# A change to a kernel

A Trainium2 kernel in raw Bass for eight cores. Each change is traced through the code before it is run; then its result is given, and at the end why.

## The inputs

From the reference program:

~~~python
D_MODEL = 1024
BATCH = 1
SEQ = 1024
DEPTH = 1
N_HEADS_A = 16
N_KV_A = 2
HEAD_DIM_A = 64
GROUP_A = N_HEADS_A // N_KV_A
CMP_BLOCK = 32
CMP_STRIDE = 16
CMP_HIDDEN = 128
SEL_BLOCK = 64
SEL_TOPK = 16
WINDOW = 512
Q_BLOCK = 128
N_HEADS_R = 4
KEY_DIM_R = 128
VAL_DIM_R = 256
RET_CHUNK = 128
D_FF = ((8 * D_MODEL + 767) // 768) * 256
ROPE_THETA = 10000.0
EPS = 1e-6
NEG = -1e30
BIG = 1e9
W_Q_A = N_HEADS_A * HEAD_DIM_A
W_KV_A = 3 * 2 * N_KV_A * HEAD_DIM_A
W_G_A = 3 * N_HEADS_A
W_Q_R = N_HEADS_R * KEY_DIM_R
W_K_R = N_HEADS_R * KEY_DIM_R
W_V_R = N_HEADS_R * VAL_DIM_R
W_G_R = N_HEADS_R * VAL_DIM_R
W_MERGE = 2 * D_MODEL
IN_WIDTHS = (W_Q_A, W_KV_A, W_G_A, W_Q_R, W_K_R, W_V_R, W_G_R, W_MERGE)
IN_SPLITS = tuple(int(v) for v in np.cumsum(IN_WIDTHS)[:-1])
N_IN = sum(IN_WIDTHS)
kernel_name = "nsa_retention_gated_hybrid_block"
_drawn_inputs = setup_inputs
def setup_inputs(seed: int = 0) -> dict:
    key = jax.random.key(seed)
    ks = jax.random.split(key, 20)
    f32 = jnp.float32
    L = DEPTH
    nrm = lambda k, shape, s: jax.random.normal(k, shape, f32) * s
    gain = lambda k: 1.0 + 0.1 * jax.random.normal(k, (L, D_MODEL), f32)
    cmp_in = CMP_BLOCK * HEAD_DIM_A
    return {
        "x": jax.random.normal(ks[0], (BATCH, SEQ, D_MODEL), f32),
        "g_pre_mix": gain(ks[1]),
        "w_in": nrm(ks[2], (L, D_MODEL, N_IN), D_MODEL ** -0.5),
        "cmp_pos_k": nrm(ks[3], (L, CMP_BLOCK, HEAD_DIM_A), 0.1),
        "cmp_w1_k": nrm(ks[4], (L, cmp_in, CMP_HIDDEN), cmp_in ** -0.5),
        "cmp_w2_k": nrm(ks[5], (L, CMP_HIDDEN, HEAD_DIM_A), CMP_HIDDEN ** -0.5),
        "cmp_pos_v": nrm(ks[6], (L, CMP_BLOCK, HEAD_DIM_A), 0.1),
        "cmp_w1_v": nrm(ks[7], (L, cmp_in, CMP_HIDDEN), cmp_in ** -0.5),
        "cmp_w2_v": nrm(ks[8], (L, CMP_HIDDEN, HEAD_DIM_A), CMP_HIDDEN ** -0.5),
        "w_branch_a": nrm(ks[9], (L, N_HEADS_A * HEAD_DIM_A, D_MODEL), (N_HEADS_A * HEAD_DIM_A) ** -0.5),
        "w_branch_b": nrm(ks[10], (L, N_HEADS_R * VAL_DIM_R, D_MODEL), (N_HEADS_R * VAL_DIM_R) ** -0.5),
        "w_out": nrm(ks[11], (L, D_MODEL, D_MODEL), D_MODEL ** -0.5),
        "g_post_mix": gain(ks[12]),
        "g_pre_ffn": gain(ks[13]),
        "w_ffn_gate": nrm(ks[14], (L, D_MODEL, D_FF), D_MODEL ** -0.5),
        "w_ffn_up": nrm(ks[15], (L, D_MODEL, D_FF), D_MODEL ** -0.5),
        "w_ffn_down": nrm(ks[16], (L, D_FF, D_MODEL), D_FF ** -0.5),
        "g_post_ffn": gain(ks[17]),
    }
def setup_inputs(seed=0):
    import zlib
    import numpy as np
    out = dict(_drawn_inputs(seed))
    spreads = {}
    factors = {'cmp_pos_k': 8.0}
    for name, (base, spread) in spreads.items():
        noise = np.random.default_rng([zlib.crc32(name.encode()), seed]).standard_normal(out[name].shape)
        drawn = base * np.exp(spread * noise) if base else spread * noise
        out[name] = __import__('jax').numpy.asarray(drawn.astype(out[name].dtype))
    for name, factor in factors.items():
        out[name] = (out[name] * factor).astype(out[name].dtype)
    return out
~~~

## The kernel

This version passes the check below. Parts that the changes do not touch are left out, as marked.

~~~python
from contextlib import ExitStack
import concourse.bass as bass
# ... lines 3 to 8 stand in the diff
P = 128
CORES = 8
S = 1024
D = 1024
KC = D // P
CH = S // P
OWN = CH - 1
WIN0 = OWN - 4
NWIN = CH - WIN0
HALF = 512
DH = 64
KV = 2
HEADS = 16
NCMP = 63
CPITCH = NCMP + 3
RH = 4
# ... lines 25 to 27 left out
EPS = 1e-6
# ... lines 29 to 32 left out
FILLERS = ("gate",) * 2 + ("merge",) * 4 + ("b",) * 2
N_FILL, FIRST_B = len(FILLERS), FILLERS.index("b")
# ... lines 35 to 52 left out
SLOT_USE = [SLOT[:b + 1].count(SLOT[b]) for b in range(NB)]
# ... lines 54 to 65 left out
def layer(nc, xt_d, x_d, w_d, const_d, rope_d, pad_d, gain_d, out_d):
    with ExitStack() as ctx:
        def sem(name):
            return ctx.enter_context(nc.semaphore(name))
        def tile(scope, name, shape, dt=F32):
            return scope.enter_context(nc.sbuf_tensor(name, [P, *shape], dt))
        def weight_slots(scope, name, n):
            place = ExitStack()
            raw = tile(place, f"w_raw_{name}", [n, BLOCK])
            place.close()
            return [(raw[:, i, :], lo[:, i, :], hi[:, i, :]) for lo in [tile(scope, f"w_lo_{name}", [n, BLOCK], FR)]
                    for hi in [tile(scope, f"w_hi_{name}", [n, BLOCK], FR)] for i in range(n)]
        slots = weight_slots(ctx, "ring", 4)
        const = tile(ctx, "const_table", [N_CONST])
# ... lines 80 to 86 stand in the diff
        ident = const[:, C_ID:C_ID + P]
        scb = ExitStack()
        G = tile(scb, "ret_state_pre", [KC, RH * P])
        xh1 = tile(scb, "x_T_hi_odd", [KC, P], FR)
        xl1 = tile(scb, "x_T_lo_odd", [KC, P], FR)
        sck = ExitStack()
        wsel, ysum = tile(sck, "sel_weight_T", [2, P]), tile(sck, "att_y_parts", [2 * P])
        sck.close()
        kodd = tile(scb, "ret_k_odd", [RH * P])
        vs = tile(scb, "sel_v_rows", [CH, P])
        scv = ExitStack()
        vcr = tile(scv, "cmp_v_rows", [CH, P])
        rows = tile(scv, "k_rows", [CH, 2 * P])
# ... lines 100 to 119 left out
        mlog = tile(sc2, "merge_gates", [2 * D])
        pth = [tile(sc2, "probs_T_hi_even", [2, HALF], FR)]
# ... lines 122 to 134 left out
        qt = tile(sc2b, "q_rope_part", [HALF])
# ... lines 136 to 152 left out
        pth.append(tile(sc3, "probs_T_hi_odd", [2, HALF], FR))
        ptl = [tile(sc3, f"probs_T_lo_{i}", [2, HALF], FR) for i in ("even", "odd")]
# ... lines 155 to 166 left out
        glog = tile(scg, "ret_gate", [D])
# ... lines 168 to 202 left out
        block = ctx.enter_context(nc.Block())
# ... lines 204 to 226 left out
        def half_split_act(act, b, half):
            if half == 0:
                act.wait_ge(raw_loaded[SLOT[b]], 16 * SLOT_USE[b])
            at = slice(half * BLOCK // 2, (half + 1) * BLOCK // 2)
# ... lines 231 to 245 left out
        def half_split_pool(pool, b, half):
            if half == 0:
                wait_hi(pool, b)
            at = slice(half * BLOCK // 2, (half + 1) * BLOCK // 2)
# ... lines 250 to 266 left out
        def project_pe(pe, out, xh, xl, b, n, per, k0=0, k1=KC, wait=True, count=True):
            for k in range(k0, k1):
# ... lines 269 to 274 left out
                at = slice(r * n, (r + 1) * n)
                mm = matmul3(out, xh[:, k, :], xl[:, k, :], hi[:, at], lo[:, at], k == 0, k == KC - 1)
                if count and r == per - 1:
# ... lines 278 to 283 left out
        aq_scale = sem("att_query_scale")
# ... lines 285 to 294 left out
        def state_pe(pe, c):
            pe.wait_ge(kp_lo, c + 1)
            pe.wait_ge(xs_lo, c + 1)
            for f in range(KC):
# ... lines 299 to 301 left out
                at = slice(f * P, (f + 1) * P)
                matmul3(ps[:, 5 + i % 3, :], xsh[:, at], xsl[:, at], kph[:, c % 2, :], kpl[:, c % 2, :],
                        True, True).then_inc(g_done, 1)
        def first_chunks_pe(pe):
            for b, bank, done in ((B_KR, 3, kr_done), (B_KV, 0, kv_done)):
                for k0, k1 in ((0, 2), (2, 4), (4, KC)):
                    for c in range(2):
                        if b == B_KR and k0 != 2:
                            pe.wait_ge(x_lo, c + 1 if k0 == 0 else x_n(c))
                        mm = project_pe(pe, ps[:, bank + c, :], *x_of(c), b, HALF, 4, k0, k1, wait=c == 0, count=False)
                        if k1 == KC:
                            mm.then_inc(done, 1)
        def stage1_pe(pe):
            first_chunks_pe(pe)
            state_pe(pe, 0)
            for c in range(2, CH):
# ... lines 318 to 320 left out
                project_pe(pe, ps[:, c % 2, :], xh, xl, B_KV, HALF, 4, wait=False, count=False).then_inc(kv_done, 1)
                pe.wait_ge(kr_out, RH * (c - 1))
                project_pe(pe, ps[:, 3 + c % 2, :], xh, xl, B_KR, HALF, 4, wait=False, count=False).then_inc(kr_done, 1)
                if c >= WIN0:
                    if c > WIN0:
                        pe.wait_ge(kw_out, c - WIN0)
                    project_pe(pe, ps[:, 2, 0:2 * P], xh, xl, B_KW, 2 * P, 8, wait=c == WIN0, count=False)\
# ... lines 328 to 331 left out
        def x_part(c, first):
            return slice(0, KC // 2) if first else slice(KC // 2 if c < 2 else 0, KC)
# ... lines 334 to 346 left out
        def x_rms_act(act, c):
            act.wait_ge(x_ms, c + 1)
            nc.scalar.activation(rms[:, c:c + 1], ms[:, c:c + 1], ACT.Sqrt).then_inc(x_rms, 1)
# ... lines 350 to 358 left out
        def values_out_act(act, c):
            act.wait_ge(kv_done, c + 1)
            act.wait_ge(x_rstd, c + 1)
            for dst, at in ((vs, 2 * P), (vcr, 3 * P), (rows, 0)):
                w = 2 * P if dst is rows else P
                done = nc.scalar.activation(dst[:, c, :], ps[:, c % 2, at:at + w], ACT.Copy, scale=rstd[:, c:c + 1])
            done.then_inc(kv_out, 1)
        def keys_out_act(act, c):
# ... lines 367 to 370 left out
            for h in range(RH):
                at = slice(h * P, (h + 1) * P)
                nc.scalar.activation(key_rows(c)[:, at], ps[:, 3 + c % 2, at], ACT.Copy,
                                     scale=kscale[:, c, h:h + 1]).then_inc(kr_out, 1)
        def stage1_act(act):
# ... lines 376 to 398 left out
            for c in range(1, CH):
# ... lines 400 to 407 left out
                if c >= WIN0:
                    act.wait_ge(kw_done, c - WIN0 + 1)
                    nc.scalar.activation(wrows[:, :, c - WIN0, :], ps[:, 2, 0:2 * P].rearrange("p (a n) -> p a n", a=2), ACT.Copy,
                                         scale=rstd[:, c:c + 1]).then_inc(kw_out, 1)
# ... lines 412 to 421 left out
        def x_mean_dve(dve, c):
            col = slice(c, c + 1)
            dve.wait_ge(x_sq, c + 1)
            nc.vector.tensor_scalar(ms[:, col], ss[:, col], 1.0 / D, EPS, ALU.mult, ALU.add).then_inc(x_ms, 1)
        def x_scale_dve(dve, c):
            col = slice(c, c + 1)
            dve.wait_ge(x_rms, c + 1)
            nc.vector.reciprocal(rstd[:, col], rms[:, col]).then_inc(x_rstd, 1)
            dve.wait_ge(x_rstd, c + 1)
            decay = const[:, C_DK + RH * c:C_DK + RH * (c + 1)]
            if c < OWN:
                nc.vector.tensor_scalar(kscale[:, c, :], decay, rstd[:, col], rstd[:, col], ALU.mult, ALU.mult)\
                    .then_inc(x_ks, 1)
            else:
                nc.vector.tensor_scalar(kscale[:, c, :], decay, rstd[:, col], None, ALU.mult).then_inc(x_ks, 1)
                nc.vector.tensor_scalar(aqscale[:], rstd[:, col], ATT_SCALE, None, ALU.mult).then_inc(aq_scale, 1)
        def state_dve(dve, c):
            for f in range(KC):
# ... lines 440 to 442 left out
                if c == 0:
                    nc.vector.tensor_scalar(G[:, f, :], ps[:, 5 + i % 3, :], g, None, ALU.mult).then_inc(g_added, 1)
                else:
                    dve.wait_ge(g_added, i - KC + 1)
                    nc.vector.scalar_tensor_tensor(out=G[:, f, :], in0=ps[:, 5 + i % 3, :], scalar=g, in1=G[:, f, :],
                                                   op0=ALU.mult, op1=ALU.add).then_inc(g_added, 1)
# ... lines 449 to 454 left out
        def stage1_dve(dve):
# ... lines 456 to 461 left out
            first_block(slice(0, BLOCK // 2), first_hi, first_lo)
            x_lo_dve(dve, 1, first=True)
            first_block(slice(BLOCK // 2, BLOCK), block_hi, block_lo)
# ... lines 465 to 487 left out
        def rope_pool(pool, x, part, table, heads, half, done):
# ... lines 489 to 491 left out
            def of(i):
                return table[:, i * half:(i + 1) * half].unsqueeze(1).to_broadcast([P, heads, half])
            tt(p4[:, :, 0, :], x4[:, :, 1, :], of(2), ALU.mult).then_inc(rope_step, 1)
            tt(p4[:, :, 1, :], x4[:, :, 0, :], of(1), ALU.mult).then_inc(rope_step, 1)
# ... lines 496 to 498 left out
            cos = table[:, 0:half].unsqueeze(1).to_broadcast([P, 2 * heads, half])
            tt(x3, x3, cos, ALU.mult).then_inc(rope_step, 1)
            steps[0] += 1
            pool.wait_ge(rope_step, steps[0])
            tt(x, x, part, ALU.add).then_inc(done, 1)
        def x_gain_pool(pool, c, first=False):
# ... lines 505 to 509 left out
            g = const[:, C_GT + k.start:C_GT + k.stop].unsqueeze(2).to_broadcast([P, k.stop - k.start, P])
            nc.gpsimd.tensor_tensor(xt[:, c % 2, k], xt[:, c % 2, k], g, ALU.mult).then_inc(x_gain, 1)
# ... lines 512 to 540 left out
        def stage1_sp(sp):
# ... lines 542 to 547 left out
            for c in range(2):
                at = slice(c * BLOCK // 2, (c + 1) * BLOCK // 2)
# ... lines 550 to 563 left out
                sp.wait_ge(xs_lo, c - 1)
                x_rows(c)
                if c == 2:
                    load_sp(sp, 4)
                    load_sp(sp, 5)
        qa_out, gate_out, qr_out = sem("q_out"), sem("gate_out"), sem("ret_q_out")
        q_roped, qr_roped = sem("q_roped"), sem("ret_q_roped")
        t_done, t_act, t_dve = sem("turned"), sem("turned_act"), sem("turned_dve")
        pads_set, c2_set = sem("pads_set"), sem("stage2_consts_set")
        gs_hi, gs_lo = sem("ret_pre_hi"), sem("ret_pre_lo")
        cmp_pos, cmp_hb, cmp_hid, cmp_kv, cmp_out, cmp_lo = (
            sem("cmp_positions"), sem("cmp_bias"), sem("cmp_hidden"), sem("cmp_kv"), sem("cmp_kv_out"), sem("cmp_k_lo"))
        cmp_up, keys_twice = [sem("cmp_in_k_lower"), sem("cmp_in_v_lower")], sem("keys_twice")
# ... lines 577 to 584 stand in the diff
            return 5 + i % 3
        def turn_pe(pe, i, sources):
            if i < 3:
                pe.wait_ge(g_added, KC * OWN)
            else:
                pe.wait_ge(t_act, i - 2)
                pe.wait_ge(t_dve, i - 2)
            for j, src in enumerate(sources):
                mm = nc.tensor.transpose(ps[:, t_bank(i), j * P:(j + 1) * P], src, ident)
            mm.then_inc(t_done, 1)
        def vr_bank(h):
            return (4, 3, 4, 4)[h]
        def values_pe(pe, h):
# ... lines 598 to 604 left out
            project_pe(pe, ps[:, vr_bank(h), 0:DV], XH, XL, B_VR + h, DV, 8, count=False)
# ... lines 606 to 623 left out
        def inner_pe(pe):
            pe.wait_ge(t_act, T_Q + 1)
            pe.wait_ge(t_dve, T_Q + 1)
            for h in range(RH):
                at = slice(h * P, (h + 1) * P)
                mm = nc.tensor.matmul(ps[:, INNER_BANK, at], kT[:, at], qdT[:, at], start=True, stop=True)
            mm.then_inc(in_done, 1)
        def retention_pe(pe, h):
            at = slice(h * P, (h + 1) * P)
# ... lines 633 to 648 left out
        def stage2_pe(pe):
# ... lines 650 to 653 left out
            for g in range(2):
                pe.wait_ge(kv_out, OWN + g)
                project_pe(pe, ps[:, g, :], XH, XL, B_QA + 2 * g, HALF, 4)
# ... lines 657 to 663 left out
            project_pe(pe, ps[:, 3, :], XH, XL, B_QR, HALF, 4)
# ... lines 665 to 699 left out
        def turned_keys(i):
            if i in (T_KS0, T_KS1):
                return kk, klo, slice((i == T_KS1) * HALF, ((i == T_KS1) + 1) * HALF), HALF
            return (kkw, klw, slice(0, HALF), HALF) if i == T_KW0 else (kkw, klw, slice(HALF, HALF + P), P)
        def turned_keys_act(act, i):
            hi, _, at, w = turned_keys(i)
            act.wait_ge(t_done, i + 1)
            for v in range(KV):
                half = slice(64 * v, 64 * v + 64)
                done = nc.scalar.activation(hi[half, v, at], ps[half, t_bank(i), 0:w], ACT.Copy)
            done.then_inc(t_act, 1)
        def turned_keys_dve(dve, i):
            hi, lo, at, w = turned_keys(i)
            dve.wait_ge(t_act, i + 1)
            for v in range(KV):
                half = slice(64 * v, 64 * v + 64)
# ... lines 716 to 724 left out
        def turned_cmp_act(act, i):
            act.wait_ge(t_done, i + 1)
            nc.scalar.activation(turned_cmp(i)[:, 0], by_offset(i, slice(0, 64)), ACT.Copy).then_inc(t_act, 1)
        def turned_cmp_dve(dve, i):
            dve.wait_ge(t_done, i + 1)
            nc.vector.tensor_copy(turned_cmp(i)[:, 1], by_offset(i, slice(64, 128))).then_inc(t_dve, 1)
# ... lines 731 to 739 left out
        def value_out_act(act, h):
# ... lines 741 to 743 left out
            nc.scalar.activation(vo[:, h % 2, :], ps[:, vr_bank(h), 0:DV], ACT.Copy, scale=rs_own).then_inc(vo_out, 1)
# ... lines 745 to 756 left out
        def stage2_act(act):
# ... lines 758 to 761 left out
            turned_cmp_act(act, T_VC0)
            act.wait_ge(multiplied, n_mult(B_QA + 1))
            act.wait_ge(aq_scale, 1)
            nc.scalar.activation(qrow[:, 0:HALF], ps[:, 0, :], ACT.Copy, scale=aqscale[:]).then_inc(qa_out, 1)
            split_act(act, B_QR)
            act.wait_ge(multiplied, n_mult(B_QA + 3))
            nc.scalar.activation(qrow[:, HALF:D], ps[:, 1, :], ACT.Copy, scale=aqscale[:]).then_inc(qa_out, 1)
            split_act(act, B_QR + 1)
            turned_keys_act(act, T_KS1)
            turned_cmp_act(act, T_KC1)
            turned_cmp_act(act, T_VC1)
            split_act(act, B_VR)
            act.wait_ge(multiplied, n_mult(B_GATE))
# ... lines 775 to 781 stand in the diff
            split_act(act, B_VR + 1)
            turned_keys_act(act, T_KW0)
            turned_keys_act(act, T_KW1)
            act.wait_ge(t_done, T_K + 1)
            nc.scalar.activation(kT[:, 0:256], ps[:, t_bank(T_K), 0:256], ACT.Copy).then_inc(t_act, 1)
            value_out_act(act, 0)
            state_split_act(act, 1)
            split_act(act, B_VR + 2)
            value_out_act(act, 1)
            state_split_act(act, 2)
            hidden_act(act, 0)
            act.wait_ge(t_done, T_Q + 1)
            nc.scalar.activation(qdT[:, 0:256], ps[:, t_bank(T_Q), 0:256], ACT.Copy).then_inc(t_act, 1)
# ... lines 795 to 801 left out
            nc.scalar.activation(gates[:], gates[:], ACT.Exp, scale=-1.0).then_inc(g_exp, 1)
# ... lines 803 to 838 left out
        def stats_dve(dve, h):
            dve.wait_ge(o_out, h + 1)
            nc.vector.bn_stats(bst[:, h, :], ret[:, h, :]).then_inc(bn, 1)
        def stage2_dve(dve):
            for b in range(B_QA + 1, B_GATE + 1):
                split_dve(dve, b)
            turned_keys_dve(dve, T_KS0)
            turned_cmp_dve(dve, T_KC0)
            turned_cmp_dve(dve, T_VC0)
            for t, x in enumerate((kcs, vcs)):
                pos = const[:, C_POS + 16 * t:C_POS + 16 * (t + 1)].rearrange("p (n r) -> p r n", n=2)
                for v in range(KV):
                    spare = x[0:64, v, :].rearrange("p (r e n) -> p r e n", e=2, n=CPITCH)[:, :, :, NCMP + 1:]
                    for e in range(2):
                        done = nc.vector.tensor_copy(spare[:, :, e, :], pos[64 * e:64 * e + 64])
                done.then_inc(cmp_pos, 1)
            split_dve(dve, B_QR)
# ... lines 856 to 861 stand in the diff
            turned_cmp_dve(dve, T_VC1)
            nc.vector.tensor_copy(maskr[:, 0:P], const[:, C_MASK + P:C_MASK + 2 * P]).then_inc(c2_set, 1)
            nc.vector.tensor_copy(maskr[:, P:2 * P], const[:, C_MASK:C_MASK + P]).then_inc(c2_set, 1)
            nc.vector.tensor_copy(maskr[:, 2 * P:], const[:, C_MASK + 2 * P:C_MASK + N_MASK]).then_inc(c2_set, 1)
            nc.vector.tensor_copy(identr[:], ident).then_inc(c2_set, 1)
            state_split_dve(dve, 0)
            split_dve(dve, B_VR + 1)
            turned_keys_dve(dve, T_KW0)
            turned_keys_dve(dve, T_KW1)
            dve.wait_ge(t_act, T_K + 1)
            nc.vector.tensor_copy(kT[:, 256:512], ps[:, t_bank(T_K), 256:512]).then_inc(t_dve, 1)
            state_out_dve(dve, 0)
# ... lines 874 to 883 left out
            nc.vector.tensor_tensor(im[:], ps[:, INNER_BANK, :], const[:, C_DEC:C_DEC + RH * P], ALU.mult).then_inc(im_out, 1)
# ... lines 885 to 897 left out
            nc.vector.tensor_scalar(gates[:], gates[:], 1.0, None, ALU.add).then_inc(g_one, 1)
            dve.wait_ge(g_one, 1)
            nc.vector.reciprocal(gates[:], gates[:]).then_inc(g_inv, 1)
            dve.wait_ge(g_inv, 1)
            nc.vector.tensor_scalar(gates[:, 0:48:3], gates[:, 0:48:3], const[:, C_VALID:C_VALID + 1], None, ALU.mult)\
                .then_inc(g_ok, 1)
            dve.wait_ge(g_ok, 1)
            dve.wait_ge(cmp_out, 2)
            dve.wait_ge(pads_set, 3)
            nc.vector.tensor_tensor(kcl[0:64, :, 0:NCMP], ps[0:64, CMP_BANK, 0:KV * NCMP].rearrange("p (v n) -> p v n", v=KV),
                                    kch[0:64, :, 0:NCMP].bitcast(F32), ALU.subtract).then_inc(cmp_lo, 1)
            nc.vector.tensor_tensor(vC[0:NCMP, :, DH:P], ps[0:NCMP, CMP_BANK, 256:256 + P].rearrange("p (v n) -> p v n", v=KV),
                                    vC[0:NCMP, :, 0:DH].bitcast(F32), ALU.subtract).then_inc(cmp_lo, 1)
            state_out_dve(dve, 3)
            max_dve(dve, 0, 0)
            max_dve(dve, 0, 1)
            weights_dve(dve, 0, 0)
            weights_dve(dve, 0, 1)
            max_dve(dve, 1, 0)
# ... lines 917 to 941 stand in the diff
            pool.wait_ge(qa_out, 1)
            rope_pool(pool, qrow[:, 0:HALF], qt[:], const[:, C_ROPEA:C_ROPEA + 96], 8, 32, q_roped)
            for t, (i, x) in enumerate(((T_KC1, kcs), (T_VC1, vcs))):
                pool.wait_ge(t_act, i + 1)
                pool.wait_ge(t_dve, i + 1)
                pool.wait_ge(cmp_pos, t + 1)
                pool.dma_start(x[64:128, :, 0:15 * CPITCH], x[0:64, :, CPITCH:16 * CPITCH]).then_inc(cmp_up[t], 16)
            pool.wait_ge(q_roped, 1)
            pool.wait_ge(qr_out, RH)
            rope_pool(pool, qrr[:], qt[:], const[:, C_ROPER:C_ROPER + 192], RH, 64, qr_roped)
            pool.wait_ge(qr_roped, 1)
            pool.wait_ge(qa_out, 2)
            pool.wait_ge(gs_lo, 2)
            rope_pool(pool, qrow[:, HALF:D], qt[:], const[:, C_ROPEA:C_ROPEA + 96], 8, 32, q_roped)
# ... lines 956 to 960 left out
            for v in range(KV):
                there, here = slice(64 * (1 - v), 64 * (1 - v) + 64), slice(64 * v, 64 * v + 64)
                for x in (kk, kkw):
                    w = S if x is kk else NWIN * P
                    pool.dma_start(x[there, v, 0:w], x[here, v, 0:w]).then_inc(keys_twice, 16)
            for n, (x, v) in enumerate(((vs[:], vS), (wrows[:, 1], vW))):
                x = x.rearrange("p c (v d) -> p c v d", v=KV)
                nc.gpsimd.tensor_copy(v[:, :, :, 0:DH], x).then_inc(v_hi, 1)
                pool.wait_ge(v_hi, n + 1)
                nc.gpsimd.tensor_tensor(v[:, :, :, DH:P], x, v[:, :, :, 0:DH].bitcast(F32), ALU.subtract).then_inc(v_lo, 1)
        tq_done, q_hi, q_lo, q_set = sem("q_turned"), sem("q_hi"), sem("q_lo"), sem("q_rows_set")
        att_s, att_nm, att_exp = sem("att_scores"), sem("att_neg_max"), sem("att_exp")
        att_c, att_w, att_p = sem("att_weight_steps"), sem("att_weights"), sem("att_probs_weighted")
        att_t, pt_hi, pt_lo = sem("att_turned"), sem("probs_T_hi"), sem("probs_T_lo")
        w_sel, y_sum = sem("sel_weight_T"), sem("att_y_parts")
# ... lines 976 to 982 stand in the diff
                  [("win", kb) for kb in range(4)], [("win", 4), ("cmp", 5)]]
        STEPS = 4 * HEADS
        O_BANK, F_BANK, T_BANK = 6, 7, 4
        def step(s):
            return 2 * (s // 8) + s % 2, s % 8 // 2
        def turned_by(p, part):
            return 8 * (p // 2) + 4 * part + 3 + p % 2
        def next_part(s):
            return 2 * (s // 8) + 2 + s % 8 // 4, s % 4 // 2
        FILL, FILL_STEPS = KC * N_FILL, STEPS - 3
        FILL_TO = []
        for s_ in range(STEPS):
            last_ = FILL_TO[-1] if s_ else KC
            taken_ = last_ % KC == 0 and s_ > 0 and (s_ == 1 or FILL_TO[-2] < last_ or
                                                     last_ // KC in (4, 5) and FILL_TO[-4] < last_)
            FILL_TO.append(last_ if taken_ or s_ == 0 else
                           min(round(KC + (FILL - KC) * (s_ + 1) / FILL_STEPS), (last_ // KC + 1) * KC, FILL))
        FILLED_AT = [-1] + [min(s_ for s_ in range(STEPS) if FILL_TO[s_] >= KC * (j + 1)) for j in range(1, N_FILL)]
# ... lines 1001 to 1006 stand in the diff
            kv = p * KV // HEADS
            qa, qb = q2[:, p, :], q1[:, p % 4, :]
            def keys(out, k_hi, k_lo, masks):
                nc.tensor.matmul(out, qa, k_hi, start=True, stop=False)
                for col, w, m in masks:
                    nc.tensor.matmul(out[:, col:col + w], identr[:], m, start=False, stop=False)
                return nc.tensor.matmul(out, qb, k_lo, start=False, stop=True)
            edge, diag, last = maskr[:, 0:P], maskr[:, P:2 * P], maskr[:, P:N_MASK]
            if part == 0:
                pe.wait_ge(q_set, max(p + 1, 4))
            if p >= 1:
                pe.wait_ge(att_exp, 3 * p - 2 if part == 0 else 3 * p)
            if part == 0:
                keys(ps[:, 0, :], kk[:, kv, 0:HALF], klo[:, kv, 0:HALF], [])
                keys(ps[:, 1, :], kk[:, kv, HALF:S], klo[:, kv, HALF:S], [(3 * P, P, diag)]).then_inc(att_s, 1)
            else:
                keys(ps[:, 2, :], kkw[:, kv, 0:HALF], klw[:, kv, 0:HALF], [(0, P, edge)])
                keys(ps[:, 3, 0:P + DH], kkw[:, kv, HALF:], klw[:, kv, HALF:], [(0, P + DH, last)]).then_inc(att_s, 1)
        def probs_pe(pe, s):
# ... lines 1026 to 1029 left out
            for j, (kind, kb) in enumerate(GROUPS[g]):
# ... lines 1031 to 1033 left out
            if g == 3:
                mm = nc.tensor.transpose(ps[:, T_BANK + s % 2, 2 * P:3 * P], rg[:, p % 4, 1:2].to_broadcast([P, P]), ident)
            mm.then_inc(att_t, 1)
        def pv_pe(pe, u):
# ... lines 1038 to 1042 left out
            for j, (kind, kb) in enumerate(GROUPS[g]):
                w = DH if kind == "cmp" else P
                v = {"sel": vS[:, kb % CH, kv, :], "win": vW[:, kb % NWIN, kv, :], "cmp": vC[0:DH, kv, :]}[kind]
                at = slice(2 * P, 4 * P) if kind == "sel" else slice(0, 2 * P)
# ... lines 1047 to 1052 left out
        def fill_pe(pe, m0, m1):
            for m in range(m0, m1):
                j, k = divmod(m, KC)
                if k == 0:
                    pe.wait_ge(*((fill_out, j) if j else (o_out, 2)))
                    if j in (4, 5):
                        pe.wait_ge(tr_lo, j - 3)
                if k % 4 == 0 and FILLERS[j] == "b":
                    pe.wait_ge(tr_lo, k // 4 + 1)
                hi, lo = turned[0] if FILLERS[j] == "b" else (XH, XL)
                project_pe(pe, ps[:, F_BANK, :], hi, lo, B_FILL + 2 * j, HALF, 4, k, k + 1)
# ... lines 1064 to 1105 left out
        def exp_act(act, p, part):
            def exp(kind, out, src):
                b = BR[kind]
                nc.scalar.activation(out, src, ACT.Exp, bias=nm[:, p % 2, b:b + 1],
                                     accum_out=ls[:, p % 2, b:b + 1]).then_inc(att_exp, 1)
            act.wait_ge(att_nm, 2 * p + part + 1)
            if p >= 3:
                act.wait_ge(att_t, turned_by(p - 3, part))
            if p >= 2:
                act.wait_ge(att_w, 3 * (p - 2) + (1 if part == 0 else 3))
            if part == 0:
                exp("sel", Ps[:, p % 3, :], two_banks(0))
            else:
                exp("win", Pw[:, p % 3, 0:NWIN * P], two_banks(2)[:, 0:NWIN * P])
# ... lines 1120 to 1131 stand in the diff
        def pair_sum_dve(dve, pair):
            dve.wait_ge(pv_done, 4 * pair + 4)
            dve.wait_ge(w_sel, 2 * pair + 2)
            nc.vector.tensor_tensor(ysum[:], ps[:, O_BANK, 2 * P:4 * P], wsel[:].rearrange("p a n -> p (a n)"), ALU.mult)\
                .then_inc(y_sum, 1)
            dve.wait_ge(y_sum, 2 * pair + 1)
            if pair >= 1:
                dve.wait_ge(y_T, pair)
            for a in range(2):
                here, at = slice(64 * a, 64 * a + 64), slice(a * P, (a + 1) * P)
                for part, out in ((a, ya), (1 - a, yb)):
                    half = slice(64 * part, 64 * part + 64)
                    done = nc.vector.tensor_tensor(out[here, :], ps[half, O_BANK, at], ysum[half, at], ALU.add)
            done.then_inc(y_sum, 1)
        def pair_add(engine, ops, pair):
# ... lines 1147 to 1150 left out
            ops.tensor_tensor(yT[:], ya[:], yb[:], ALU.add).then_inc(y_T, 1)
        def pair_lo(engine, ops, pair):
            engine.wait_ge(y_hi, pair + 1)
            hi, lo = turned[1]
            ops.tensor_tensor(lo[:, pair, :], yT[:], hi[:, pair, :].bitcast(F32), ALU.subtract).then_inc(att_y, 1)
        def stage3_act(act):
            for s in range(STEPS):
                for j in range(N_FILL):
                    if s - 1 == FILLED_AT[j]:
                        fill_act(act, j)
                probs_act(act, s)
                if s % 2 == 1 and s + 8 <= STEPS:
# ... lines 1163 to 1173 stand in the diff
                    if s - 1 == TURN_AT[i]:
                        rows_act(act, i)
                for b in SPLIT_AT:
                    if b not in DVE_HI and s in (SPLIT_AT[b] - 1, SPLIT_AT[b]):
                        half_split_act(act, b, s + 1 - SPLIT_AT[b])
            for j in range(N_FILL):
                if FILLED_AT[j] == STEPS - 1:
                    fill_act(act, j)
            act.wait_ge(fill_out, N_FILL)
            nc.scalar.activation(mlog[:], mlog[:], ACT.Sigmoid).then_inc(m_sig, 1)
        def max_dve(dve, p, part):
            i = p % 2
            dve.wait_ge(att_s, 2 * p + part + 1)
# ... lines 1187 to 1191 left out
        def weights_dve(dve, p, part):
            i = p % 2
            branches = (1,) if part == 0 else (2, 0)
            for n, b in enumerate(branches):
                dve.wait_ge(att_exp, 3 * p + 1 + part + n)
                nc.vector.reciprocal(li[:, i, b:b + 1], ls[:, i, b:b + 1]).then_inc(att_c, 1)
            if p >= 4:
                dve.wait_ge(att_t, turned_by(p - 4, 1))
            for n, b in enumerate(branches):
                dve.wait_ge(att_c, 3 * p + 1 + part + n)
                nc.vector.tensor_scalar(rg[:, p % 4, b:b + 1], li[:, i, b:b + 1], 1e30, gates[:, 3 * p + b:3 * p + b + 1],
                                        ALU.min, ALU.mult).then_inc(att_w, 1)
        def weigh_pool(pool, p):
            pool.wait_ge(att_w, 3 * p + 3)
            for kind, at in (("win", slice(0, NWIN * P)), ("cmp", slice(NWIN * P, NWIN * P + DH))):
                x = Pw[:, p % 3, at]
                w = rg[:, p % 4, BR[kind]:BR[kind] + 1].to_broadcast([P, at.stop - at.start])
                done = nc.gpsimd.tensor_tensor(x, x, w, ALU.mult)
            done.then_inc(att_p, 1)
        def stage3_pool(pool):
            pool.wait_ge(cmp_lo, 2)
            split_pool(pool, B_FILL + 1)
            for p in range(2):
                split_pool(pool, B_FILL + 2 + p)
                weigh_pool(pool, p)
            for s in range(STEPS):
                if s % 4 == 1 and s // 4 + 4 < HEADS:
                    query_pool(pool, s // 4 + 4)
                if s % 8 == 3 and s >= 8:
                    pair_add(pool, nc.gpsimd, s // 8 - 1)
                if s % 4 == 3 and s + 6 < STEPS:
# ... lines 1223 to 1228 stand in the diff
                    if s in (SPLIT_AT[b], SPLIT_AT[b] + 1):
# ... lines 1230 to 1235 stand in the diff
                if s % 2 == 0 and s + 8 < STEPS:
                    max_dve(dve, *next_part(s))
                for b in DVE_HI:
                    if s == SPLIT_AT[b] - 1:
                        hi_dve(dve, b)
                if s % 8 == 1 and s >= 8:
                    pair_sum_dve(dve, s // 8 - 1)
                for i in range(2):
                    if s - 1 == TURN_AT[i]:
                        rows_dve(dve, i)
                if s in range(2, 2 + RH):
# ... lines 1247 to 1254 stand in the diff
        tr, tr_hi, tr_lo = sem("rows_turned"), sem("rows_T_hi"), sem("rows_T_lo")
        m_sig, b_out, a_out, mixed = sem("merge_sigmoid"), sem("branch_b_out"), sem("branch_a_out"), sem("mixed")
        o_sq, o_ms, o_rms, o_rs = sem("o_sq"), sem("o_ms"), sem("o_rms"), sem("o_rstd")
        o_gain, o_nrm, x_mid, h_row = sem("o_gained"), sem("o_normed"), sem("x_mid_done"), sem("h_rows")
        sqrt_ready, x_gained = sem("sqrt_ready"), sem("x_own_gained")
        h_sq, h_ms, h_rms, h_rs = sem("h_sq"), sem("h_ms"), sem("h_rms"), sem("h_rstd")
        f_silu, f_hid, f_t, f_hi, f_lo = sem("f_silu"), sem("f_hidden"), sem("f_turned"), sem("f_hi"), sem("f_lo")
        e_sq, e_ms, e_rms, e_rs = sem("e_sq"), sem("e_ms"), sem("e_rms"), sem("e_rstd")
        first_out, e_gain, e_y, stored = sem("first_half_out"), sem("e_gained"), sem("e_y"), sem("out_stored")
        ROW_BANKS = (F_BANK, F_BANK, 0, 1, 0, 1)
        def rows_pe(pe, i, src):
            if i >= 1:
# ... lines 1267 to 1271 left out
        def early_rows_pe(pe, i):
            pe.wait_ge(fill_out, 4 + i)
            pe.wait_ge(r_y, 1)
            rows_pe(pe, i, ret[:].rearrange("p h e -> p (h e)"))
        TURNED = {"mix": (0, 1), "h": (1, 3)}
        def turned_of(i):
            hi, lo = turned[1 if i >= 4 else 0]
            at = (slice(None), slice(4 * (i % 2), 4 * (i % 2) + 4), slice(None))
# ... lines 1280 to 1288 left out
        def rows_project_pe(pe, which, b, bank, half, k0=0, k1=4):
# ... lines 1290 to 1295 left out
            project_pe(pe, ps[:, bank, :], hi, lo, b - half, HALF, 4, 4 * half + k0, 4 * half + k1)
        def mix_whole_pe(pe, b, bank):
            pe.wait_ge(tr_hi, 3)
            pe.wait_ge(raw_loaded[SLOT[b]], 16 * SLOT_USE[b])
            for k in range(4):
                mm = nc.tensor.matmul(ps[:, bank, :], mixT[:, k, :], raw_of(b)[:, k * HALF:(k + 1) * HALF],
# ... lines 1302 to 1307 left out
        def ffn_down_pe(pe, j):
# ... lines 1309 to 1314 left out
            for n in range(2):
                for t in range(2):
                    at = slice(t * D + n * HALF, t * D + (n + 1) * HALF)
# ... lines 1318 to 1366 left out
        def sqrt_ready_act(act):
            nc.scalar.activation(tot[:, 15:16], const[:, C_VALID:C_VALID + 1], ACT.Sqrt).then_inc(sqrt_ready, 1)
# ... lines 1369 to 1372 left out
        def stage4_act(act):
# ... lines 1374 to 1383 left out
            for g in range(2):
                act.wait_ge(multiplied, n_mult(B_WO + 2 + g))
                sq_act(act, ps[:, 6 + g, :], g, junk4[:, g * HALF:(g + 1) * HALF], o_sq)
# ... lines 1387 to 1395 left out
            nc.scalar.activation(tot[:, 8:9], tot[:, 7:8], ACT.Sqrt).then_inc(h_rms, 1)
            split_act(act, B_FFN + 5)
            for j in range(FCH):
# ... lines 1399 to 1404 left out
                nc.scalar.activation(sg[:, j % 2, :], ps[:, gate_up_bank(j), 0:256], ACT.Silu, scale=tot[:, 9:10]).then_inc(f_silu, 1)
# ... lines 1406 to 1411 left out
            for g in range(2):
                act.wait_ge(*((first_out, 1) if g == 0 else (multiplied, n_mult(DOWN[-1]))))
                sq_act(act, ps[:, 6 + g, :], 10 + g, h2[:, g * HALF:(g + 1) * HALF], e_sq)
            root_act(act, 10, e_sq, e_ms, e_rms)
        def root_act(act, c, sq, m, r):
            act.wait_ge(m, 1)
            act.wait_ge(sq, 2)
            nc.scalar.activation(tot[:, c + 4:c + 5], tot[:, c + 1:c + 2], ACT.Sqrt, bias=tot[:, c + 3:c + 4], scale=1.0 / D)\
# ... lines 1420 to 1429 left out
        def half_mean_dve(dve, c, sq, m):
            dve.wait_ge(sq, 1)
            nc.vector.tensor_scalar(tot[:, c + 3:c + 4], tot[:, c:c + 1], 1.0 / D, EPS, ALU.mult, ALU.add).then_inc(m, 1)
        def rows_rstd_dve(dve, c, r, rs):
            dve.wait_ge(r, 1)
            nc.vector.reciprocal(tot[:, c + 5:c + 6], tot[:, c + 4:c + 5]).then_inc(rs, 1)
            dve.wait_ge(rs, 1)
        def stage4_dve(dve):
# ... lines 1438 to 1441 left out
            def half(g):
                return slice(g * HALF, (g + 1) * HALF)
            splits(range(ATT_SPLITS.stop, B_WO))
            dve.wait_ge(m_sig, 1)
            for g in range(2):
                dve.wait_ge(multiplied, n_mult(B_WA + 2 + g))
                nc.vector.tensor_tensor(ps[:, 4 + g, :], ps[:, 4 + g, :], mlog[:, half(g)], ALU.mult).then_inc(a_out, 1)
                dve.wait_ge(a_out, g + 1)
                dve.wait_ge(b_out, 1)
                nc.vector.tensor_tensor(mix[:, half(g)], ps[:, 4 + g, :], tb[:, half(g)], ALU.add).then_inc(mixed, 1)
# ... lines 1452 to 1456 left out
            nc.vector.tensor_tensor(ps[:, 4, :], ps[:, 6, :], gain[:, 1, half(0)], ALU.mult).then_inc(o_gain, 1)
            rows_rstd_dve(dve, 0, o_rms, o_rs)
            dve.wait_ge(o_gain, 1)
            nc.vector.scalar_tensor_tensor(out=h2[:, half(0)], in0=ps[:, 4, :], scalar=tot[:, 5:6],
                                           in1=xg[:, half(0)], op0=ALU.mult, op1=ALU.add).then_inc(h_row, 1)
            nc.vector.scalar_tensor_tensor(out=ps[:, 5, :], in0=ps[:, 7, :], scalar=tot[:, 5:6],
                                           in1=gain[:, 1, half(1)], op0=ALU.mult, op1=ALU.mult).then_inc(o_nrm, 1)
            rows_dve(dve, 4)
            dve.wait_ge(o_nrm, 1)
            nc.vector.tensor_tensor(h2[:, half(1)], ps[:, 5, :], xg[:, half(1)], ALU.add).then_inc(h_row, 1)
            splits((B_FFN + 1, B_FFN + 2))
            for g in range(2):
                nc.vector.scalar_tensor_tensor(out=x2[:, half(g)], in0=ps[:, 6 + g, :], scalar=tot[:, 5:6],
                                               in1=gain[:, 0, half(g)], op0=ALU.mult, op1=ALU.mult).then_inc(o_nrm, 1)
            for g in range(2):
                dve.wait_ge(o_nrm, g + 2)
                nc.vector.tensor_tensor(x2[:, half(g)], x2[:, half(g)], xown[:, half(g)], ALU.add).then_inc(x_mid, 1)
# ... lines 1474 to 1476 left out
            nc.vector.tensor_scalar(tot[:, 7:8], tot[:, 6:7], 1.0 / D, EPS, ALU.mult, ALU.add).then_inc(h_ms, 1)
            dve.wait_ge(h_rms, 1)
            nc.vector.reciprocal(tot[:, 9:10], tot[:, 8:9]).then_inc(h_rs, 1)
            splits(range(B_FFN + 4, B_FFN + 6))
            dve.wait_ge(h_rs, 1)
            for j in range(FCH):
# ... lines 1483 to 1486 left out
                nc.vector.scalar_tensor_tensor(out=hd[:, j % 2, :], in0=ps[:, gate_up_bank(j), 256:512], scalar=tot[:, 9:10],
                                               in1=sg[:, j % 2, :], op0=ALU.mult, op1=ALU.mult).then_inc(f_hid, 1)
# ... lines 1489 to 1493 left out
            for g in range(2):
# ... lines 1495 to 1498 left out
                nc.vector.tensor_tensor(y[:, half(g)], ps[:, 6 + g, :], gain[:, 2, half(g)], ALU.mult).then_inc(e_gain, 1)
            rows_rstd_dve(dve, 10, e_rms, e_rs)
            for g in range(2):
                dve.wait_ge(e_gain, g + 1)
                nc.vector.scalar_tensor_tensor(out=y[:, half(g)], in0=y[:, half(g)], scalar=tot[:, 15:16],
                                               in1=x2[:, half(g)], op0=ALU.mult, op1=ALU.add).then_inc(e_y, 1)
        def stage4_pool(pool):
            pool.wait_ge(m_sig, 1)
            pool.wait_ge(pv_done, PV_GROUPS)
            nc.gpsimd.tensor_tensor(tb[:], ret[:].rearrange("p h e -> p (h e)"), mlog[:, D:2 * D], ALU.mult).then_inc(b_out, 1)
# ... lines 1509 to 1512 left out
            nc.gpsimd.tensor_tensor(xg[:], xown[:], gain[:, 1, :], ALU.mult).then_inc(x_gained, 1)
            pool.wait_ge(x_gained, 1)
            pool.wait_ge(mid_loaded, 16)
            nc.gpsimd.tensor_tensor(gain[:, 1, :], gain[:, 1, :], gain[:, 0, :], ALU.mult).then_inc(x_gained, 1)
            pool.dma_start(gain[:, 2, :], gain_d[:, 2, :]).then_inc(end_loaded, 16)
        @block.sync
        def _(sp):
# ... lines 1520 to 1528 left out
            for g in range(2):
                sp.wait_ge(e_y, g + 1)
                sp.dma_start(out_d[:, g * HALF:(g + 1) * HALF], y[:, g * HALF:(g + 1) * HALF]).then_inc(stored, 16)
# ... lines 1532 to 1556 left out
def kernel(**inputs):
# ... lines 1558 to 1570 left out
    def halves(w):
        return blocks_of(w[:, 0:HALF], 4) + blocks_of(w[:, HALF:2 * HALF], 4)
# ... lines 1573 to 1585 left out
    gate, up = a["w_ffn_gate"][0], a["w_ffn_up"][0]
    down = blocks_of(a["w_ffn_down"][0], 2)
    gate_up = []
    for j in range(FCH):
        at = slice(256 * j, 256 * (j + 1))
        gate_up.append(blocks_of(np.concatenate([gate[:, at], up[:, at]], 1), 4))
# ... lines 1592 to 1600 left out
        half = d // 2
# ... lines 1602 to 1652 left out
~~~

## The check

Each version is built for the chip and then run in the instruction-level simulator with its race detector on. The run must end, and the outputs must be finite and agree with the reference within bounds. A version can fail by a data race, a semaphore race, a deadlock, NaN or inf, wrong values, a read of memory that it has not written, or a refusal by the build. The simulator fills memory that was never written with NaN and refuses most reads of bytes that still belong to an earlier tile.

## Change 1, to the kernel above

~~~diff
--- before.py
+++ after.py
@@ -3,6 +3,7 @@
 from concourse import mybir
 F32 = mybir.dt.float32
 FR = mybir.dt.float32r
+I32 = mybir.dt.int32
 ALU = mybir.AluOpType
 ACT = mybir.ActivationFunctionType
 AX = mybir.AxisListType
@@ -80,7 +81,7 @@
         ss, ms, rms, rstd = (tile(ctx, n, [CH]) for n in ("sum_sq", "mean_sq", "rms", "rstd"))
         kscale = tile(ctx, "key_scale", [CH, RH])
         qscale = tile(ctx, "query_scale", [RH])
-        aqscale = tile(ctx, "att_query_scale", [1])
+        aqscale, half_rs = tile(ctx, "att_query_scale", [1]), tile(ctx, "half_rstd", [2])
         tot = tile(ctx, "row_stats", [16])
         bst, mv, lnv = tile(ctx, "ret_bn", [RH, 6]), tile(ctx, "ret_mean_var", [RH, 2]), tile(ctx, "ret_ln", [3, RH])
         ps = ctx.enter_context(nc.psum_tensor("ps", [P, 8, HALF], F32))
@@ -577,8 +578,8 @@
         vo_out, R_out = sem("ret_v_out"), sem("ret_state_out")
         q_scale = sem("ret_q_scale")
         in_done, im_out, o_done, o_out = sem("ret_inner_done"), sem("ret_inner_out"), sem("ret_o_done"), sem("ret_o_out")
-        bn, agg, ln_ve, ln_std, ln_rs, ret_ln = (
-            sem("ret_bn"), sem("ret_agg"), sem("ret_var"), sem("ret_std"), sem("ret_rstd"), sem("ret_normed"))
+        bn, agg, ln_rs, ln_fold, ret_ln = (
+            sem("ret_bn"), sem("ret_agg"), sem("ret_rstd_steps"), sem("ret_rstd_folded"), sem("ret_normed"))
         rs_own = rstd[:, OWN:OWN + 1]
         T_KS0, T_KC0, T_VC0, T_KS1, T_KC1, T_VC1, T_KW0, T_KW1, T_K, T_Q = range(10)
         def t_bank(i):
@@ -775,7 +776,7 @@
             nc.scalar.activation(gates[:], ps[:, 2, 0:48], ACT.Copy, scale=rs_own).then_inc(gate_out, 1)
             state_split_act(act, 0)
             act.wait_ge(multiplied, n_mult(B_QR + 1))
-            act.wait_ge(q_scale, 1)
+            act.wait_ge(q_scale, 3)
             for h in range(RH):
                 at = slice(h * P, (h + 1) * P)
                 nc.scalar.activation(qrr[:, at], ps[:, 3, at], ACT.Copy, scale=qscale[:, h:h + 1]).then_inc(qr_out, 1)
@@ -856,6 +857,8 @@
             split_dve(dve, B_QR + 1)
             turned_keys_dve(dve, T_KS1)
             dve.wait_ge(kr_roped, CH)
+            for i, half in enumerate((0.5, -0.5)):
+                nc.vector.tensor_scalar(half_rs[:, i:i + 1], rs_own, half, None, ALU.mult).then_inc(q_scale, 1)
             nc.vector.tensor_scalar(qscale[:], const[:, C_DQ:C_DQ + RH], rs_own, None, ALU.mult).then_inc(q_scale, 1)
             split_dve(dve, B_VR)
             turned_cmp_dve(dve, T_KC1)
@@ -917,25 +920,41 @@
             max_dve(dve, 1, 1)
             weights_dve(dve, 1, 0)
             weights_dve(dve, 1, 1)
+        v_, t_, r_ = (lnv[:, i, :] for i in range(3))
         def norm_stats_dve(dve):
             dve.wait_ge(bn, RH)
             for h in range(RH):
                 nc.vector.bn_aggr(mv[:, h, :], bst[:, h, :]).then_inc(agg, 1)
-            dve.wait_ge(agg, RH)
-            nc.vector.tensor_scalar(lnv[:, 0, :], mv[:, :, 1], EPS, None, ALU.add).then_inc(ln_ve, 1)
-        def norm_dve(dve):
-            dve.wait_ge(ln_std, 1)
-            nc.vector.reciprocal(lnv[:, 2, :], lnv[:, 1, :]).then_inc(ln_rs, 1)
-            dve.wait_ge(ln_rs, 1)
-            nc.vector.scalar_tensor_tensor(out=lnv[:, 0, :], in0=mv[:, :, 0], scalar=-1.0, in1=lnv[:, 2, :],
-                                           op0=ALU.mult, op1=ALU.mult).then_inc(ln_rs, 1)
+        def first_root_pool(pool):
+            pool.wait_ge(agg, RH)
+            nc.gpsimd.tensor_scalar(v_, mv[:, :, 1], EPS, None, ALU.add).then_inc(ln_rs, 1)
+            pool.wait_ge(ln_rs, 1)
+            nc.gpsimd.tensor_scalar(t_.bitcast(I32), v_.bitcast(I32), 1, None, ALU.arith_shift_right).then_inc(ln_rs, 1)
+            pool.wait_ge(ln_rs, 2)
+            nc.gpsimd.tensor_scalar(r_.bitcast(I32), t_.bitcast(I32), -1.0, float(0x5f3759df), ALU.mult, ALU.add)\
+                .then_inc(ln_rs, 1)
+        def newton_pool(pool, i):
+            pool.wait_ge(ln_rs, 3 + 4 * i)
+            nc.gpsimd.tensor_tensor(t_, r_, r_, ALU.mult).then_inc(ln_rs, 1)
+            pool.wait_ge(ln_rs, 4 + 4 * i)
+            nc.gpsimd.tensor_tensor(t_, t_, v_, ALU.mult).then_inc(ln_rs, 1)
+            pool.wait_ge(ln_rs, 5 + 4 * i)
+            nc.gpsimd.tensor_scalar(t_, t_, -0.5, 1.5, ALU.mult, ALU.add).then_inc(ln_rs, 1)
+            pool.wait_ge(ln_rs, 6 + 4 * i)
+            nc.gpsimd.tensor_tensor(r_, r_, t_, ALU.mult).then_inc(ln_rs, 1)
+        def fold_pool(pool):
+            pool.wait_ge(ln_rs, 3 + 4 * NEWTON)
+            nc.gpsimd.tensor_tensor(v_, r_, half_rs[:, 1:2].to_broadcast([P, RH]), ALU.mult).then_inc(ln_fold, 1)
+            nc.gpsimd.tensor_tensor(r_, r_, half_rs[:, 0:1].to_broadcast([P, RH]), ALU.mult).then_inc(ln_fold, 1)
+            pool.wait_ge(ln_fold, 2)
+            nc.gpsimd.tensor_tensor(v_, v_, mv[:, :, 0], ALU.mult).then_inc(ln_fold, 1)
         def norm_act(act, h):
-            act.wait_ge(ln_rs, 2)
+            act.wait_ge(ln_fold, 3)
             nc.scalar.activation(ret[:, h, :], ret[:, h, :], ACT.Identity, bias=lnv[:, 0, h:h + 1],
                                  scale=lnv[:, 2, h:h + 1]).then_inc(ret_ln, 1)
         def norm_pool(pool):
             pool.wait_ge(ret_ln, RH)
-            pool.wait_ge(r_silu, 1)
+            pool.wait_ge(fill_out, 2)
             flat = ret[:].rearrange("p h e -> p (h e)")
             nc.gpsimd.tensor_tensor(flat, flat, glog[:], ALU.mult).then_inc(r_y, 1)
         def stage2_pool(pool):
@@ -976,7 +995,7 @@
         y_T, y_hi, att_y = sem("att_y_T"), sem("att_y_T_hi"), sem("att_y_T_lo")
         v_hi, v_lo = sem("v_hi"), sem("v_lo")
         g_exp, g_one, g_inv, g_ok = sem("gate_exp"), sem("gate_one"), sem("gate_sigmoid"), sem("gate_valid")
-        fill_out, r_silu, r_y = sem("fill_out"), sem("ret_silu"), sem("ret_y_done")
+        fill_out, g_tanh, r_y = sem("fill_out"), sem("ret_gate_tanh"), sem("ret_y_done")
         q_zero, q_one = sem("q_zeros_set"), sem("q_ones_set")
         BR = {"cmp": 0, "sel": 1, "win": 2}
         GROUPS = [[("sel", kb) for kb in range(4)], [("sel", kb) for kb in range(4, 8)],
@@ -1001,6 +1020,7 @@
         BLOCK_AT = [-1, -1] + [min(s_ for s_ in range(STEPS) if FILL_TO[s_] >= 4 * (i + 1)) for i in range(2, 2 * N_FILL)]
         SPLIT_AT = {b: BLOCK_AT[b - 4 - B_FILL] + 4 + (b == B_FILL + 5) for b in ATT_SPLITS}
         assert max(SPLIT_AT.values()) + 1 < STEPS
+        NEWTON = 3
         NORM_AT, TURN_AT = FILLED_AT[1] + 1, (FILLED_AT[3] + 1, FILLED_AT[4] + 1)
         assert FILL_TO[-1] == FILL and TURN_AT[-1] < STEPS
         def scores_pe(pe, p, part):
@@ -1120,12 +1140,20 @@
                 exp("cmp", Pw[:, p % 3, NWIN * P:NWIN * P + DH], ps[:, 3, P:P + DH])
         def fill_act(act, j):
             act.wait_ge(multiplied, n_mult(B_FILL + 2 * j + 1))
+            if FILLERS[j] == "gate":
+                nc.scalar.activation(glog[:, j * HALF:(j + 1) * HALF], ps[:, F_BANK, :], ACT.Tanh, scale=half_rs[:, 0:1]).then_inc(g_tanh, 1)
+                return
             if FILLERS[j] == "b":
                 dst, scale = ret[:].rearrange("p h e -> p (h e)"), 1.0
             else:
-                dst, scale = (glog if FILLERS[j] == "gate" else mlog)[:], rs_own
+                dst, scale = mlog[:], rs_own
             at = j - FILLERS.index(FILLERS[j])
             nc.scalar.activation(dst[:, at * HALF:(at + 1) * HALF], ps[:, F_BANK, :], ACT.Copy, scale=scale).then_inc(fill_out, 1)
+        def gate_dve(dve, j):
+            at = slice(j * HALF, (j + 1) * HALF)
+            dve.wait_ge(g_tanh, j + 1)
+            nc.vector.scalar_tensor_tensor(out=glog[:, at], in0=glog[:, at], scalar=1.0, in1=ps[:, F_BANK, :],
+                                           op0=ALU.add, op1=ALU.mult).then_inc(fill_out, 1)
         def pair_hi_act(act, pair):
             act.wait_ge(y_T, pair + 1)
             nc.scalar.activation(turned[1][0][:, pair, :], yT[:], ACT.Copy).then_inc(y_hi, 1)
@@ -1163,11 +1191,6 @@
                     exp_act(act, *next_part(s - 1))
                 if s % 8 == 5 and s >= 8:
                     pair_hi_act(act, s // 8 - 1)
-                if s == NORM_AT:
-                    act.wait_ge(ln_ve, 1)
-                    nc.scalar.activation(lnv[:, 1, :], lnv[:, 0, :], ACT.Sqrt).then_inc(ln_std, 1)
-                    act.wait_ge(fill_out, 2)
-                    nc.scalar.activation(glog[:], glog[:], ACT.Silu).then_inc(r_silu, 1)
                 if s in range(NORM_AT + 2, NORM_AT + 2 + RH):
                     norm_act(act, s - NORM_AT - 2)
                 for i in range(2):
@@ -1223,6 +1246,12 @@
                     weigh_pool(pool, next_part(s - 1)[0])
                 if s % 8 == 6 and s >= 8:
                     pair_lo(pool, nc.gpsimd, s // 8 - 1)
+                if s == 2 + RH:
+                    first_root_pool(pool)
+                if s in range(3 + RH, 3 + RH + NEWTON):
+                    newton_pool(pool, s - 3 - RH)
+                if s == 3 + RH + NEWTON:
+                    fold_pool(pool)
                 if s == NORM_AT + RH:
                     norm_pool(pool)
                 for b in SPLIT_AT:
@@ -1230,6 +1259,9 @@
                         half_split_pool(pool, b, s - SPLIT_AT[b])
         def stage3_dve(dve):
             for s in range(STEPS):
+                for j in range(FILLERS.count("gate")):
+                    if s - 1 == FILLED_AT[j]:
+                        gate_dve(dve, j)
                 if s % 2 == 1 and s >= 3 and s - 2 + 8 <= STEPS:
                     weights_dve(dve, *next_part(s - 3))
                 probs_dve(dve, s)
@@ -1247,8 +1279,6 @@
                     stats_dve(dve, s - 2)
                 if s == 2 + RH:
                     norm_stats_dve(dve)
-                if s == NORM_AT + 1:
-                    norm_dve(dve)
             pair_sum_dve(dve, HEADS // 2 - 1)
             pair_add(dve, nc.vector, HEADS // 2 - 1)
             pair_lo(dve, nc.vector, HEADS // 2 - 1)
~~~

### Trace

**1. Hunks in order.**
- `I32` alias.
- `half_rs`, a new [P, 2] fp32 tile, 8 bytes per partition.
- Semaphores `ln_ve`, `ln_std`, `r_silu` go; `ln_fold`, `g_tanh` come; `ln_rs` gets a new count.
- ACT waits `q_scale` 3 instead of 1.
- DVE writes two `half_rs` columns.
- The reciprocal root of the variance moves from ACT and DVE to Pool: `first_root_pool`, `newton_pool`, `fold_pool`, on `lnv` as `v_`, `t_`, `r_`.
- `norm_act` waits `ln_fold` 3; `norm_pool` waits `fill_out` 2.
- `NEWTON = 3`.
- `fill_act` for a gate writes Tanh to `glog`; `gate_dve` completes it from bank 7 and increments `fill_out`.
- The stage 3 schedules of ACT, Pool and DVE change to match.

**2. Is the algebra right?** The old gate was silu(g), with g = `rs_own` × PSUM. Now `glog` = (tanh(0.5·rs·ps) + 1)·ps. Since silu(g) = 0.5·g·(1 + tanh(g/2)), what is missing is 0.5·rs. `fold_pool` puts it into the scale, `r_ * half_rs[0]`, and into the bias, `r_ * half_rs[1] * mean` with the minus sign in column 1. The Identity activation gives 0.5·rs·(x − mean)·rstd. The product in `norm_pool` is exact up to rounding.

**3. Is `half_rs` written before each read, and does `q_scale` count correctly?** DVE issues column 0, column 1 and then `qscale`, one increment each, total 3. ACT waits for 3, so a partial count cannot release it. ACT's Tanh comes later on the same queue. Pool waits `qr_out` at `RH` in stage 2, and ACT makes those increments after its `q_scale` wait. Pool is therefore ordered too. `rs_own` was waited for on DVE by `dve.wait_ge(x_rstd, c + 1)` with c = OWN.

**4. Root chain counts.** `first_root_pool` gives `ln_rs` 1, 2, 3. `newton_pool(0)` waits 3, 4, 5, 6 and ends at 7; i = 1 waits 7 to 10 and ends at 11; i = 2 waits 11 to 14 and ends at 15. `fold_pool` waits 3 + 4·3 = 15. Every increment is Pool's own and each is waited for before the next, so every read after write in the chain has its semaphore. `mv` is read after `agg` reaches RH. All three `lnv` rows are written before they are read.

**5. Values of the seed.** The shift acts on int32 bits. The second instruction converts to fp32: the constant 0x5f3759df lies between 2^30 and 2^31, where fp32 spacing is 128, so the seed is off by at most about a hundred units of the last mantissa place. That is far below the seed's own few percent error. Three Newton steps bring it to fp32 level. Since v = var + EPS is positive, no NaN starts here.

**6. Operand legality.** All Pool operands are SBUF: `lnv`, `mv`, `half_rs`. `bitcast` on an AP and `to_broadcast` on a [P, 1] slice both appear in existing lines. The Trainium skill does not say that Pool lacks an arithmetic shift in a scalar operation, nor that it has one. This stays a residual risk. `gate_dve` has one SBUF and one PSUM input, within the one PSUM tensor input that VectorE allows.

**7. Does the fold race with itself?** The first line reads `r_` and writes `v_`; the second writes `r_` in place with no wait between. This is a write after read on one engine. Elsewhere Pool does wait in such a case: `pool.wait_ge(x_gained, 1)` stands before `gain[:, 1, :]` is rewritten. The GPSIMD page of the Trainium skill says core k begins instruction N+1 when it has finished its share of N, and that staleness arises when a different core wrote the partitions. Here each core reads and writes its own 16 partitions, so its reads have ended before its write starts. On the chip the order holds. Whether the detector accepts it is not shown by any line. The third line waits `ln_fold` 2, covering both writes.

**8. `fill_out` with two incrementing engines.** Gate 0: PE finishes, ACT makes Tanh (`g_tanh` 1), DVE raises `fill_out` to 1. PE starts filler 1 only after `fill_out` ≥ 1; DVE's second increment follows `g_tanh` 2. PE starts filler 2 after 2, and ACT's merge increment follows that matmul. The increments are a chain: no wait can be met by another increment. ACT's and DVE's reads of bank 7 are ordered by `g_tanh`, and PE's overwrite by `fill_out`, which implies both.

**9. Schedule.** `FILL_TO` runs 8, 8, 11, 12, 13, 14, 14, 15, 16, so `FILLED_AT[1]` = 8 and `NORM_AT` = 9. DVE runs `gate_dve(0)` at s = 0 and `gate_dve(1)` at s = 9; ACT runs the matching Tanh in the same steps, before `probs_act`. PE holds at 16 for s = 9 and asks for `fill_out` 2 at s = 10, so DVE has a step. Filler 0 needs `o_out` 2, and no printed line of `stage3_dve` produces it; PE's step order and the maker of `o_out` are left out.

**10. Pool against ACT.** DVE aggregates at s = 6. Pool does the root at 6, Newton at 7, 8, 9 and the fold at 10. ACT's `norm_act` starts at 11. Before the fold Pool waits in `weigh_pool` at s = 7 for p = 3, `att_w` 12, which DVE gives at s = 9. That needs ACT's exponent at s = 7 and Tanh at s = 9, both before 11. Pool's half splits through s = 10 need ACT conversions of s ≤ 10. No cycle appears. The middle `norm_act` calls run at 12 and 13, the last at 14; `norm_pool` then waits `ret_ln` 4, and ACT at 11 to 14 needs only Pool work done earlier.

**11. Removed waits.** The ACT wait on `fill_out` 2 protected its Silu on `glog`. The only reader now is `norm_pool`, which waits `fill_out` 2 itself, and DVE's second gate write carries that increment. `ret` is covered by `ret_ln`.

**12. Weighing.** No certain fault was found. The riskiest new access is bank 7 read by DVE after ACT; `dve.wait_ge(g_tanh, j + 1)` and the `fill_out` increment on DVE close it. Two open points remain: the unwaited rewrite of `r_` in the fold, which would show as a data race if the detector refuses it, and the Pool shift, which would show at the build. The forecast is a pass with moderate confidence.

Verdict before the run: it passes the check (chance of passing: 62 in 100).

### Result

The version was refused by the build.

~~~text
AssertionError: tensor_scalar on nc.gpsimd: op0=arith_shift_right and op1=bypass must each be one of bypass, add, subtract, mult, max, min, is_equal, is_gt, is_ge, is_le, is_lt, the Pool engine's TENSOR_SCALAR op set (neuron-cc: NCC_IXCG966 "Instruction engine check failed (Pool)"; a bit-vector op pair is a Vector-engine-only form there, NCC_IBIR766). not_equal and the bit-vector ops run on nc.vector.tensor_scalar; divide, pow, mod and abs_max on neither engine's tensor_scalar
  line 1563, in layer: @block.gpsimd
  line 1567, in _: stage3_pool(pool)
  line 1250, in stage3_pool: first_root_pool(pool)
  line 932, in first_root_pool: nc.gpsimd.tensor_scalar(t_.bitcast(I32), v_.bitcast(I32), 1, None, ALU.arith_shift_right).then_inc(ln_rs, 1)
~~~

## Trying a fix

Steps 6 and 12 named this risk: line 932's `arith_shift_right` is outside Pool's `TENSOR_SCALAR` set, and the message puts bit-vector ops on `nc.vector`. The repair needs that shift on DVE, ordered by `ln_rs`. Moving its EPS addition too, after `norm_stats_dve`, avoids a Pool-DVE-Pool round trip.

~~~diff
--- before.py
+++ after.py
@@ -926,9 +926,9 @@
             for h in range(RH):
                 nc.vector.bn_aggr(mv[:, h, :], bst[:, h, :]).then_inc(agg, 1)
+            dve.wait_ge(agg, RH)
+            nc.vector.tensor_scalar(v_, mv[:, :, 1], EPS, None, ALU.add).then_inc(ln_rs, 1)
+            dve.wait_ge(ln_rs, 1)
+            nc.vector.tensor_scalar(t_.bitcast(I32), v_.bitcast(I32), 1, None, ALU.arith_shift_right).then_inc(ln_rs, 1)
         def first_root_pool(pool):
-            pool.wait_ge(agg, RH)
-            nc.gpsimd.tensor_scalar(v_, mv[:, :, 1], EPS, None, ALU.add).then_inc(ln_rs, 1)
-            pool.wait_ge(ln_rs, 1)
-            nc.gpsimd.tensor_scalar(t_.bitcast(I32), v_.bitcast(I32), 1, None, ALU.arith_shift_right).then_inc(ln_rs, 1)
             pool.wait_ge(ln_rs, 2)
             nc.gpsimd.tensor_scalar(r_.bitcast(I32), t_.bitcast(I32), -1.0, float(0x5f3759df), ALU.mult, ALU.add)\
~~~

DVE makes `ln_rs` 1 and 2; Pool's retained wait for 2 precedes its seed, so 3 to 15 stay unchanged. `agg` RH precedes every read of `mv`. No space is added, and DVE waits only on its own work. The remaining risks are the int32 seed arithmetic on Pool and the unwaited rewrite of `r_` in the fold, which the build refusal may have hidden. A pass is more likely than not. Chance of passing: 72 in 100.

The patched version passed the check.

The run confirms the shift on DVE and Pool's int32 seed instruction with mult and add. It also raised no race on `fold_pool`'s unwaited rewrite of `r_`; the patched version was not run on a chip. The patch cures the fault, and `ln_rs` keeps its counts up to 15. It gives up part of the move to Pool: the `EPS` addition and the shift stay on DVE. No other printed Pool instruction shifts.

## Why change 1 failed

The rule that decides the case comes from the message: on Pool, a `tensor_scalar` must take both of its ops from that engine's set, and a bit-vector op belongs on the Vector engine. The refusal comes while the program is built, so neither the order of the waits nor the seed's value was put to the test. Before the change these lines needed no shift: DVE added `EPS`, ACT took the root with `ACT.Sqrt`, and DVE formed the reciprocal.

On a chip. The build refuses this version, so no program exists and nothing reaches a chip.

The trace in hindsight. Steps 6 and 12 met the fault and left it open as a "residual risk", and step 12 still forecast a pass. Step 5 had reasoned about the seed's value as though the shift would run. What the print offered was a sign, not proof: the Pool instructions it shows in `rope_pool`, `x_gain_pool` and `weigh_pool` use only `ALU.mult` and `ALU.add`, those in `stage2_pool` and `pair_lo` use `ALU.subtract`, and the change brings a new kind of op to that engine. The Trainium skill's page "DVE: scalar operands, raw-bit mode, write accounting and state across instructions" describes logical and arithmetic shifts as operations of the Vector engine's ALU. Together these were reason to weigh the refusal higher.

The other open point, step 7's in-place rewrite of `r_` in `fold_pool`, stands unchanged in the patched version, and its run raised no race. The counts in steps 4, 9 and 10 hold on recounting: `ln_rs` 15, `FILLED_AT[1]` 8, `att_w` 12. Step 11 is wrong to call `norm_pool` the only reader of `glog`: `gate_dve` reads it too, as `in0`. That read is ordered by `dve.wait_ge(g_tanh, j + 1)`, so dropping the ACT wait does no harm.

To carry over. When arithmetic moves to Pool, check each `op0` and `op1` of a `tensor_scalar` against that engine's set; a shift or other bit-vector op is refused there at build. An operation's legality that stays unsettled should weigh on the forecast.
